# A change to a kernel

A Trainium2 kernel in Tile for eight cores. Each change is traced through the code before it is run; then its result is given, and at the end why.

## The inputs

From the reference program:

~~~python
D_MODEL = 1024
BATCH = 1
SEQ = 1024
DEPTH = 1
MEM_LEN = 256
SB_HEADS = 8
SB_HEAD_DIM = D_MODEL // 16
SB_WIDTH = SB_HEADS * SB_HEAD_DIM
SB_BLOCK = 128
RET_HEADS = 4
RET_QK_DIM = D_MODEL // 8
RET_V_DIM = 2 * RET_QK_DIM
RET_QK_WIDTH = RET_HEADS * RET_QK_DIM
RET_V_WIDTH = RET_HEADS * RET_V_DIM
RET_CHUNK = 128
ROPE_BASE = 10000.0
N_BRANCHES = 2
OFF_SB_Q = 0
OFF_SB_K = OFF_SB_Q + SB_WIDTH
OFF_SB_V = OFF_SB_K + SB_WIDTH
OFF_RET_Q = OFF_SB_V + SB_WIDTH
OFF_RET_K = OFF_RET_Q + RET_QK_WIDTH
OFF_RET_V = OFF_RET_K + RET_QK_WIDTH
OFF_RET_G = OFF_RET_V + RET_V_WIDTH
OFF_GATE = OFF_RET_G + RET_V_WIDTH
IN_WIDTH = OFF_GATE + N_BRANCHES * D_MODEL
MEM_HEADS = 4
MEM_HEAD_DIM = D_MODEL // MEM_HEADS
FFN_HIDDEN = -(-8 * D_MODEL // (3 * 256)) * 256
DN_ALPHA = (2.0 * DEPTH) ** 0.25
DN_BETA = (8.0 * DEPTH) ** -0.25
LN_EPS = 1e-5
kernel_name = "hybrid_stickbreak_retention_deepnorm"
_drawn_inputs = setup_float32
def setup_float32(seed: int = 0) -> dict:
    key = jax.random.key(0)
    ks = jax.random.split(key, 24)
    nrm = lambda k, shape: jax.random.normal(k, shape, jnp.float32)
    def dense(k, fan_in, fan_out, scale=1.0):
        return nrm(k, (DEPTH, fan_in, fan_out)) * (fan_in ** -0.5) * scale
    gain = lambda k: 1.0 + 0.02 * nrm(k, (DEPTH, D_MODEL))
    bias = lambda k, n: 0.02 * nrm(k, (DEPTH, n))
    col_scale = jnp.concatenate([
        jnp.ones((OFF_SB_V,), jnp.float32),
        jnp.full((SB_WIDTH,), DN_BETA, jnp.float32),
        jnp.ones((2 * RET_QK_WIDTH,), jnp.float32),
        jnp.full((RET_V_WIDTH,), DN_BETA, jnp.float32),
        jnp.ones((RET_V_WIDTH + N_BRANCHES * D_MODEL,), jnp.float32)])
    mem_kv_scale = jnp.concatenate([jnp.ones((D_MODEL,), jnp.float32),
                                    jnp.full((D_MODEL,), DN_BETA, jnp.float32)])
    return {
        "x": nrm(ks[0], (BATCH, SEQ, D_MODEL)),
        "mem": nrm(ks[1], (BATCH, MEM_LEN, D_MODEL)),
        "w_in": dense(ks[2], D_MODEL, IN_WIDTH) * col_scale,
        "b_gate": bias(ks[3], N_BRANCHES * D_MODEL),
        "w_sb_o": dense(ks[4], SB_WIDTH, D_MODEL),
        "w_ret_o": dense(ks[5], RET_V_WIDTH, D_MODEL),
        "w_mix_o": dense(ks[6], D_MODEL, D_MODEL, DN_BETA),
        "ln1_g": gain(ks[7]),
        "ln1_b": bias(ks[8], D_MODEL),
        "w_mem_q": dense(ks[9], D_MODEL, D_MODEL),
        "w_mem_kv": dense(ks[10], D_MODEL, 2 * D_MODEL) * mem_kv_scale,
        "w_mem_o": dense(ks[11], D_MODEL, D_MODEL, DN_BETA),
        "ln2_g": gain(ks[12]),
        "ln2_b": bias(ks[13], D_MODEL),
        "w_ffn_in": dense(ks[14], D_MODEL, 2 * FFN_HIDDEN, DN_BETA),
        "w_ffn_out": dense(ks[15], FFN_HIDDEN, D_MODEL, DN_BETA),
        "ln3_g": gain(ks[16]),
        "ln3_b": bias(ks[17], D_MODEL),
    }
def setup_float32(seed=0):
    import zlib
    import numpy as np
    out = dict(_drawn_inputs(seed))
    spreads = {}
    factors = {'b_gate': 38.346,
     'ln1_g': 7.769,
     'ln1_b': 8.092,
     'ln2_g': 7.929,
     'ln2_b': 7.542,
     'ln3_g': 8.162,
     'ln3_b': 8.212}
    for name, (base, spread) in spreads.items():
        noise = np.random.default_rng([zlib.crc32(name.encode()), seed]).standard_normal(out[name].shape)
        drawn = base * np.exp(spread * noise) if base else spread * noise
        out[name] = __import__('jax').numpy.asarray(drawn.astype(out[name].dtype))
    for name, factor in factors.items():
        out[name] = (out[name] * factor).astype(out[name].dtype)
    return out
def setup_inputs():
    return {k: jnp.asarray(v).astype(jnp.bfloat16) for k, v in setup_float32(0).items()}
~~~

## The kernel

This version passes the check below.

~~~python
import math
import ml_dtypes
import numpy as np
import concourse.bass as bass
from concourse import mybir
from concourse.libnrt import PhysicalAddress, get_dma_mask_from_physical, logical_to_physical_core_id
BF = mybir.dt.bfloat16
F32 = mybir.dt.float32
ACT = mybir.ActivationFunctionType
ALU = mybir.AluOpType
AX = mybir.AxisListType
ALPHA = 2.0 ** 0.25
EPS = 1e-5
GROUPS = [list(range(8))]
def input_shard_spec():
    return {}
def _chip(arm):
    base = arm.logical - arm.logical % 8
    return arm.logical % 8, [logical_to_physical_core_id(base + r, arm.node_id_4, trn_type="TRN2") for r in range(8)]
def _engines(src, dsts, per):
    free, got = 0xFFFF, {}
    for d in sorted(dsts, key=lambda d: bin(get_dma_mask_from_physical(src, d)).count("1")):
        ok = [e for e in range(16) if (free & get_dma_mask_from_physical(src, d)) >> e & 1][:per]
        assert len(ok) == per
        got[d] = sum(1 << e for e in ok)
        free &= ~got[d]
    return got
def _send_all(tc, cc, sem, pieces_of):
    for arm in tc.SwitchCoreId([mybir.EngineType.Pool]):
        rank, phys = _chip(arm)
        masks = _engines(phys[rank], phys, 2)
        transfers = []
        for r in range(8):
            pa = PhysicalAddress.from_phys(phys[r])
            transfers.append(bass.RemoteDMATransfer(
                dma_engine_mask=masks[phys[r]],
                pieces=[([a], [bass.Dst(b, rid=pa.rid, pnc=pa.pnc, write_sem=sem.sem)]) for a, b in pieces_of(rank, r)],
            ))
        cc.remote_dma_fused(transfers)
def _send_qk(tc, cc, sem, src, dst):
    for arm in tc.SwitchCoreId([mybir.EngineType.Pool]):
        rank, phys = _chip(arm)
        to = [phys[rank], phys[rank ^ 1]]
        masks = _engines(phys[rank], to, 8)
        cc.remote_dma_fused([bass.RemoteDMATransfer(
            dma_engine_mask=masks[d],
            pieces=[([src], [bass.Dst(dst[:, rank % 2, :], rid=PhysicalAddress.from_phys(d).rid, pnc=PhysicalAddress.from_phys(d).pnc, write_sem=sem.sem)])]) for d in to])
    cc.wait_inc(sem, 16, acquire=[dst[:]])
def _send_pair(tc, cc, sem, pieces):
    for arm in tc.SwitchCoreId([mybir.EngineType.Pool]):
        rank, phys = _chip(arm)
        peer = phys[rank ^ 1]
        pa = PhysicalAddress.from_phys(peer)
        cc.remote_dma_fused([bass.RemoteDMATransfer(
            dma_engine_mask=_engines(phys[rank], [peer], 8)[peer],
            pieces=[([a], [bass.Dst(b, rid=pa.rid, pnc=pa.pnc, write_sem=sem.sem)]) for a, b in pieces])])
    cc.wait_inc(sem, 8, acquire=[b for _, b in pieces])
def _consts():
    bf = ml_dtypes.bfloat16
    i = np.arange(128)
    ident = np.eye(128, dtype=np.float32)
    maskneg = np.where(i[None, :] >= i[:, None], -1e30, 0.0)
    mask01 = (i[None, :] >= i[:, None]).astype(np.float32)
    ones = np.ones((128, 128), np.float32)
    misc = np.concatenate([ident, maskneg, ones / 1024, ones / 256, ], 1).astype(bf)
    half = 64
    inv = (1.0 / (np.float32(10000.0) ** (np.arange(half, dtype=np.float32) / np.float32(half)))).astype(np.float32)
    ang = (np.arange(1024, dtype=np.float32)[:, None] * inv[None, :]).astype(np.float32)
    cos = np.cos(ang).T
    sin = np.sin(ang).T
    rope = np.concatenate([np.concatenate([cos, cos], 0), np.concatenate([sin, -sin], 0)], 1).astype(bf)
    lg = np.log1p(-np.exp2(-5.0 - np.arange(4, dtype=np.float64)))
    pos = np.arange(1024, dtype=np.float64)
    ksc = np.exp(lg[:, None] * (512.0 - pos)[None, :]) * (128.0 ** -0.5)
    ksc = ksc.reshape(4, 8, 128).transpose(0, 2, 1).astype(np.float32)
    isc = np.exp(lg[:, None] * (pos - 512.0)[None, :]).astype(bf)
    dec = np.where(mask01 > 0, np.exp(lg[:, None, None] * (i[None, None, :] - i[None, :, None])), 0.0) * (128.0 ** -0.5)
    return misc, rope, ksc, isc, dec.astype(np.float32)
def kernel(tc, ins, outs):
    nc = tc.nc
    out = outs[0]
    misc_np, rope_np, ksc_np, isc_np, dec_np = _consts()
    misc_d = nc.inline_tensor(misc_np, name="c_misc")
    rope_d = nc.inline_tensor(rope_np, name="c_rope")
    ksc_d = nc.inline_tensor(ksc_np, name="c_ksc")
    isc_d = nc.inline_tensor(isc_np, name="c_isc")
    dec_d = nc.inline_tensor(dec_np, name="c_dec")
    PE, AC = mybir.EngineType.PE, mybir.EngineType.Activation
    x = ins["x"][0]
    mem = ins["mem"][0]
    w_in = ins["w_in"][0]
    kt = lambda w: w.rearrange("(k p) c -> p k c", p=128)
    w_in_k = kt(w_in)
    pid = nc.sync.partition_id()
    head2 = pid // 2
    half = pid % 2
    tl = tc.sbuf_pool(name="tl", bufs=1)
    ra = tc.sbuf_pool(name="ringA", bufs=10)
    pp = tc.psum_pool(name="ps", bufs=1)
    with tl as tl, ra as ringA, pp as psp, tc.manual_schedule(engines={PE, AC, mybir.EngineType.SP, mybir.EngineType.Pool}):
        def ps(shape, dt=F32, tag="g", bufs=4):
            return psp.tile(shape, dt, name="ps", tag=tag, bufs=bufs)
        def slot(ring):
            return ring.tile([128, 8, 512], BF, name="wr", tag="wr")
        def load_cols(ring, w_k, c0, n=512):
            t = slot(ring)
            nc.sync.dma_start(out=t[:, :, 0:n], in_=w_k[:, :, c0:c0 + n])
            return t
        def load_after(ins_, load):
            tc.add_manual_dep(load.ins, ins_.ins.name, mybir.DependencyInfo(mybir.DependencyClass.Sync, mybir.DependencyReason.DATA), reason="an exchange first")
        def copy(e, out, in_):
            return nc.scalar.copy(out, in_) if e == "A" else nc.vector.tensor_copy(out, in_)
        def transpose_rows(dst, src, e):
            p = ps([128, 8, 128], BF, "t", 2)
            for k in range(8):
                nc.tensor.transpose(p[:, k, :], src[:, k * 128:(k + 1) * 128], ident)
            return copy(e, dst, p[:])
        def lin1(w, src, mn=4):
            p = ps([128, 4, 128])
            for m in range(mn):
                for k in range(8):
                    nc.tensor.matmul(p[:, m, :], w[:, k, m * 128:(m + 1) * 128], src[:, k, :], start=k == 0, stop=k == 7)
            return p
        def linT(dst_fn, wch, src, kn=8):
            for hf in range(len(wch)):
                p = ps([128, 4, 128])
                for m in range(4):
                    for k in range(kn):
                        nc.tensor.matmul(p[:, m, :], wch[hf][:, k, m * 128:(m + 1) * 128], src[:, k, :], start=k == 0, stop=k == kn - 1)
                dst_fn(hf, p)
        nc.scalar.preload_act_table_set("sigmoid_and_others")
        sbT = tl.tile([128, 4, 128], BF, name="sbT")
        rtT = tl.tile([128, 8, 128], BF, name="rtT")
        kv = tl.tile([128, 8, 512], BF, name="kv")
        gate = tl.tile([128, 16, 128], BF, name="gate")
        sg = tl.tile([128, 8, 128], BF, name="sg")
        xoT = tl.tile([128, 8, 128], BF, name="xoT")
        vT = tl.tile([128, 34], F32, name="vT")
        epsc = tl.tile([128, 1], F32, name="epsc")
        nc.gpsimd.memset(epsc[:], EPS)
        epsa = tl.tile([128, 1], F32, name="epsa")
        nc.gpsimd.memset(epsa[:], EPS / ALPHA ** 2)
        ln3 = tl.tile([128, 2, 1024], BF, name="ln3")
        misc = tl.tile([128, 4, 128], BF, name="misc")
        ident, maskneg, mean1024, mean256 = (misc[:, i, :] for i in range(4))
        IA = 1.0 / ALPHA
        with tc.sbuf_pool(name="p1", bufs=1) as p1:
            wgc = [p1.tile([128, 8, 128], BF, name="wgc%d" % t) for t in range(3)]
            xT = p1.tile([128, 8, 1024], BF, name="xT")
            wsbqk = p1.tile([128, 8, 2, 64], BF, name="wsbqk")
            wvv = p1.tile([128, 8, 192], BF, name="wvv")
            wrqk = p1.tile([128, 8, 128], BF, name="wrqk")
            krow = p1.tile([128, 8, 128], BF, name="krow")
            idle = krow[:, 0:4, :].rearrange("p a b -> p (a b)")
            nc.vector.memset(idle, 0.0)
            pw = ps([128, 512])
            def warm0(n):
                for _ in range(n):
                    nc.tensor.matmul(pw[:], idle[:, 0:128], idle, start=True, stop=True)
            warm0(13)
            def xT_in(r, n):
                nc.sync.dma_start_transpose(out=xT[:, :, r:r + n], in_=x[r:r + n, :])
            xT_in(0, 256)
            for t in range(2):
                nc.sync.dma_start(out=wsbqk[:, :, t, :], in_=w_in_k[:, :, bass.ds(pid * 64 + t * 512, 64)])
            xT_in(256, 256)
            nc.sync.dma_start(out=misc[:], in_=misc_d[:, :].rearrange("p (a b) -> p a b", b=128))
            nc.sync.dma_start(out=wvv[:, :, 0:64], in_=w_in_k[:, :, bass.ds(pid * 64 + 1024, 64)])
            nc.sync.dma_start(out=wvv[:, :, 64:192], in_=w_in_k[:, :, bass.ds(pid * 128 + 2560, 128)])
            xT_in(512, 256)
            xT_in(768, 256)
            nc.sync.dma_start_transpose(out=xoT[:], in_=x[bass.ds(pid * 128, 128), :])
            mslot = slot(ringA)
            wmkv = mslot[:, 0:4, :].rearrange("p a b -> p (a b)").rearrange("p (k t c) -> p k t c", k=8, t=2)
            memT = mslot[:, 4:8, :].rearrange("p a b -> p (a b)").rearrange("p (k c) -> p k c", k=8)
            nc.sync.dma_start_transpose(out=memT, in_=mem[:, :])
            nc.sync.dma_start(out=wrqk[:], in_=w_in_k[:, :, bass.ds(head2 * 128 + half * 512 + 1536, 128)])
            rope = p1.tile([128, 2, 1024], BF, name="rope")
            nc.sync.dma_start(out=rope[:], in_=rope_d[:, :].rearrange("p (a b) -> p a b", a=2))
            isc = p1.tile([128, 1024], BF, name="isc")
            nc.sync.dma_start(out=isc[:], in_=isc_d[bass.ds(head2, 1), :].broadcast_to([128, 1024]))
            dec = p1.tile([128, 128], F32, name="dec")
            nc.sync.dma_start(out=dec[:], in_=dec_d[bass.ds(head2, 1), :, :].rearrange("o p c -> (o p) c"))
            ksc = p1.tile([128, 8], F32, name="ksc")
            nc.sync.dma_start(out=ksc[:], in_=ksc_d[bass.ds(head2, 1), :, :].rearrange("o p c -> (o p) c"))
            vecs = tl.tile([34, 128], BF, name="vecs")
            nc.sync.dma_start(out=vecs[0:2, :], in_=ins["b_gate"][0].rearrange("(t a b) -> t a b", t=2, b=128)[:, bass.ds(pid, 1), :].rearrange("t o b -> (t o) b"))
            for i, nm in enumerate(("ln1_g", "ln1_b", "ln2_g", "ln2_b")):
                nc.sync.dma_start(out=vecs[2 + i * 8:10 + i * 8, :], in_=ins[nm][0].rearrange("(a b) -> a b", b=128))
            def load_gc(t):
                return nc.sync.dma_start(out=wgc[t][:], in_=w_in_k[:, :, bass.ds(pid * 128 + 3584 + t * 1024, 128)])
            load_gc(0)
            load_gc(1)
            qT = p1.tile([128, 1024], BF, name="qT")
            kT = p1.tile([128, 1024], BF, name="kT")
            nc.gpsimd.memset(qT[64:128, :], 0.0)
            nc.gpsimd.memset(kT[64:128, :], 0.0)
            vsb = p1.tile([128, 8, 64], BF, name="vsb")
            vrt = p1.tile([128, 8, 128], BF, name="vrt")
            def QK(r, n):
                p = ps([128, 512])
                for k in range(8):
                    nc.tensor.matmul(p[:, 0:n], wsbqk[:, k, :, :], xT[:, k, r:r + n], start=k == 0, stop=k == 7)
                nc.vector.tensor_scalar(qT[0:64, r:r + n], p[0:64, 0:n], 0.125, None, ALU.mult)
                nc.scalar.copy(kT[0:64, r:r + n], p[64:128, 0:n])
            def VV(r):
                p = ps([128, 2, 256])
                for j in range(2):
                    for k in range(8):
                        nc.tensor.matmul(p[:, j, 0:192], xT[:, k, (r + j) * 128:(r + j + 1) * 128], wvv[:, k, :], start=k == 0, stop=k == 7)
                nc.vector.tensor_copy(vsb[:, r:r + 2, :], p[:, :, 0:64])
                nc.scalar.copy(vrt[:, r:r + 2, :], p[:, :, 64:192])
            send_sb = p1.tile([64, 8, 128], BF, name="send_sb")
            send_rt = p1.tile([128, 8, 128], BF, name="send_rt")
            send_g = p1.tile([128, 3, 1024], BF, name="send_g")
            send_kv = p1.tile([128, 512], BF, name="send_kv")
            send_qk = p1.tile([128, 1024], BF, name="send_qk")
            W, WT = {}, {}
            def Z(i):
                K = (i + 1) * 128
                beta = p1.tile([128, 1024], BF, name="beta", bufs=3)
                rem = p1.tile([128, 1024], F32, name="rem", bufs=3)
                for c in range(0, K, 512):
                    n = min(512, K - c)
                    last = c + n == K
                    p = ps([128, 512], F32, "z", 2)
                    nc.tensor.matmul(p[:, 0:n], qT[:, i * 128:(i + 1) * 128], kT[:, c:c + n], start=True, stop=not last)
                    if last:
                        nc.tensor.matmul(p[:, n - 128:n], ident, maskneg, start=False, stop=True)
                    nc.scalar.activation(rem[:, c:c + n], p[:, 0:n], ACT.Sigmoid, scale=-1.0)
                    nc.scalar.activation(beta[:, c:c + n], p[:, 0:n], ACT.Sigmoid)
                R = p1.tile([128, 1024], BF, name="R", bufs=3)
                nc.gpsimd.memset(R[:, K - 1:K], 1.0)
                nc.vector.tensor_tensor_scan(R[:, K - 2::-1], rem[:, K - 1:0:-1], rem[:, K - 1:0:-1], 1.0, ALU.mult, ALU.min)
                if i < 4 or i > 5:
                    nc.gpsimd.tensor_tensor(beta[:, 0:K], beta[:, 0:K], R[:, 0:K], ALU.mult)
                else:
                    nc.vector.tensor_tensor(beta[:, 0:K], beta[:, 0:K], R[:, 0:K], ALU.mult)
                W[i] = beta
            def T(i, e):
                p = ps([128, 8, 128], BF, "t", 2)
                for j in range(i + 1):
                    nc.tensor.transpose(p[:, j, :], W[i][:, j * 128:(j + 1) * 128], ident)
                wT = p1.tile([128, 8, 128], BF, name="wT", bufs=2)
                WT[i] = wT
                return copy(e, wT[:, 0:i + 1, :], p[:, 0:i + 1, :])
            def PV(i):
                po = ps([64, 128])
                for j in range(i + 1):
                    nc.tensor.matmul(po[:], vsb[:, j, :], WT[i][:, j, :], start=j == 0, stop=j == i)
                nc.vector.tensor_copy(send_sb[:, i, :], po[:])
            rqk = p1.tile([128, 2, 1024], BF, name="rqk")
            rq, rk = rqk[:, 0, :], rqk[:, 1, :]
            rqs = p1.tile([128, 1024], BF, name="rqs")
            def RP(c):
                sl = slice(c * 512, (c + 1) * 512)
                p = ps([128, 512])
                for k in range(8):
                    nc.tensor.matmul(p[:], wrqk[:, k, :], xT[:, k, sl], start=k == 0, stop=k == 7)
                raw = p1.tile([128, 512], BF, name="rraw", bufs=2)
                nc.scalar.copy(raw[:], p[:])
                ta = p1.tile([128, 512], BF, name="ra", bufs=2)
                tb = p1.tile([128, 512], BF, name="rb", bufs=2)
                nc.vector.tensor_tensor(tb[0:64, :], raw[64:128, :], rope[64:128, 1, sl], ALU.mult)
                nc.vector.tensor_tensor(tb[64:128, :], raw[0:64, :], rope[0:64, 1, sl], ALU.mult)
                nc.vector.tensor_tensor(ta[:], raw[:], rope[:, 0, sl], ALU.mult)
                return nc.vector.tensor_tensor(send_qk[:, sl], ta[:], tb[:], ALU.add)
            def RQS():
                nc.vector.tensor_tensor(rqs[:], rq, isc[:], ALU.mult)
            st = p1.tile([128, 8, 128], BF, name="st")
            state = p1.tile([128, 7, 128], BF, name="state")
            def KR():
                p = ps([128, 8, 128], BF, "t", 2)
                for j in range(7):
                    nc.tensor.transpose(p[:, j, :], rk[:, j * 128:(j + 1) * 128], ident)
                nc.vector.tensor_tensor(krow[:, 0:7, :], p[:, 0:7, :], ksc[:, 0:7].unsqueeze(2).broadcast_to([128, 7, 128]), ALU.mult)
            def SD(h):
                p = ps([128, 4, 128])
                for a in range(4):
                    n = h * 4 + a
                    nc.tensor.matmul(p[:, a, :], rk[:, n * 128:(n + 1) * 128], rq[:, n * 128:(n + 1) * 128], start=True, stop=True)
                nc.vector.tensor_tensor(st[:, h * 4:h * 4 + 4, :], p[:], dec[:].unsqueeze(1).broadcast_to([128, 4, 128]), ALU.mult)
            def SN():
                for h in range(2):
                    ns = range(4) if h == 0 else range(4, 7)
                    p = ps([128, 4, 128])
                    for n in ns:
                        for j in range(n + 1):
                            nc.tensor.matmul(p[:, n % 4, :], krow[:, j, :], vrt[:, j, :], start=j == 0, stop=j == n)
                    nc.scalar.copy(state[:, ns[0]:ns[-1] + 1, :], p[:, 0:len(ns), :])
            def RO(h):
                p = ps([128, 4, 128])
                for a in range(4):
                    n = h * 4 + a
                    nc.tensor.matmul(p[:, a, :], vrt[:, n, :], st[:, n, :], start=True, stop=n == 0)
                    if n:
                        nc.tensor.matmul(p[:, a, :], state[:, n - 1, :], rqs[:, n * 128:(n + 1) * 128], start=False, stop=True)
                return copy("AV"[h], send_rt[:, h * 4:h * 4 + 4, :], p[:])
            def MK():
                p = ps([128, 512])
                for k in range(8):
                    nc.tensor.matmul(p[:, 0:256], wmkv[:, k, 0, :], memT[:, k, :], start=k == 0, stop=k == 7)
                for m in range(2):
                    for k in range(8):
                        nc.tensor.matmul(p[:, 256 + m * 128:384 + m * 128], memT[:, k, m * 128:(m + 1) * 128], wmkv[:, k, 1, :], start=k == 0, stop=k == 7)
                return nc.vector.tensor_copy(send_kv[:], p[:])
            def VECS():
                pv = ps([128, 64], BF, "t", 2)
                nc.tensor.transpose(pv[:, 0:34], vecs[:], ident[0:34, 0:34])
                nc.vector.tensor_copy(vT[:], pv[:, 0:34])
            def GT(t):
                for c in range(2):
                    sl = slice(c * 512, (c + 1) * 512)
                    p = ps([128, 512])
                    for k in range(8):
                        nc.tensor.matmul(p[:], wgc[t][:, k, :], xT[:, k, sl], start=k == 0, stop=k == 7)
                    if t:
                        nc.scalar.activation(send_g[:, t, sl], p[:], ACT.Sigmoid, bias=vT[:, t - 1:t])
                    else:
                        e = p1.tile([128, 512], F32, name="sgt")
                        nc.scalar.activation(e[:], p[:], ACT.Sigmoid)
                        nc.vector.tensor_tensor(send_g[:, t, sl], p[:], e[:], ALU.mult)
            QK(0, 256); warm0(2); Z(0); QK(256, 256); Z(1); Z(2); VV(0); Z(3); VV(2); T(0, "V"); T(1, "A"); PV(0); QK(512, 256); T(2, "V"); PV(1); QK(768, 256)
            Z(7); RP(0); T(3, "A"); PV(2); after_qk = RP(1)
            ca = tc.collective(replica_groups=GROUPS, shared_outs=[rqk[:], kv[:], sbT[:], rtT[:], sg[:], gate[:]], sems=5)
            cc = ca.__enter__()
            token = tl.tile([1, 1], F32, name="token")
            def sent():
                return nc.gpsimd.memset(token[:], 0.0)
            rows = lambda r: slice(r * 128, (r + 1) * 128)
            _send_qk(tc, cc, cc.sems[2], send_qk[:], rqk)
            w_mkv_k = kt(ins["w_mem_kv"][0])
            for t in range(2):
                i_ = nc.sync.dma_start(out=wmkv[:, :, t, :], in_=w_mkv_k[:, :, bass.ds(pid * 128 + t * 1024, 128)])
                load_after(sent(), i_) if t == 0 else None
            load_gc(2)
            wsbo_t = slot(ringA)
            wsbo = wsbo_t[:].rearrange("p (k h) c -> p k (h c)", h=2)
            nc.sync.dma_start(out=wsbo, in_=kt(ins["w_sb_o"][0]))
            Z(6); PV(3); VV(4); Z(5); VECS(); VV(6); T(7, "A"); GT(0); PV(7); Z(4); GT(1)
            _send_all(tc, cc, cc.sems[3], lambda rank, r: [
                (send_g[:, 0, rows(r)], sg[:, rank, :]), (send_g[:, 1, rows(r)], gate[:, rank, :])])
            cc.wait_inc(cc.sems[3], 16, acquire=[sg[:], gate[:, 0:8, :]])
            wro = [slot(ringA) for i in range(2)]
            load_after(sent(), nc.sync.dma_start(out=wro[0][:], in_=kt(ins["w_ret_o"][0])[:, :, 0:512]))
            T(6, "A"); KR(); RQS(); PV(6); SD(0); T(5, "A"); SD(1); SN(); PV(5); T(4, "A"); RO(0); PV(4); RO(1)
            _send_all(tc, cc, cc.sems[1], lambda rank, r: [
                (send_rt[:, r, :], rtT[:, rank, :]),
                (send_sb[:, r, :], sbT[(rank % 2) * 64:(rank % 2) * 64 + 64, rank // 2, :])])
            cc.wait_inc(cc.sems[1], 16, acquire=[sbT[:], rtT[:]])
            load_after(sent(), nc.sync.dma_start(out=wro[1][:], in_=kt(ins["w_ret_o"][0])[:, :, 512:1024]))
            wmix = [load_cols(ringA, kt(ins["w_mix_o"][0]), 0)]
            GT(2)
            nc.scalar.preload_act_table_set("natural_log_exp_and_others")
            _send_all(tc, cc, cc.sems[4], lambda rank, r: [(send_g[:, 2, rows(r)], gate[:, 8 + rank, :])])
            cc.wait_inc(cc.sems[4], 16, acquire=[gate[:, 8:16, :]])
            wmix.append(slot(ringA))
            load_after(sent(), nc.sync.dma_start(out=wmix[1][:], in_=kt(ins["w_mix_o"][0])[:, :, 512:1024]))
            wmq = [load_cols(ringA, kt(ins["w_mem_q"][0]), i * 512) for i in range(2)]
            MK()
            _send_all(tc, cc, cc.sems[0], lambda rank, r: [(send_kv[:], kv[:, rank, :])])
            cc.wait_inc(cc.sems[0], 16, acquire=[kv[:]])
            wmo = [slot(ringA) for i in range(2)]
            for i in range(2):
                i_ = nc.sync.dma_start(out=wmo[i][:], in_=kt(ins["w_mem_o"][0])[:, :, i * 512:(i + 1) * 512])
                load_after(sent(), i_) if i == 0 else None
            ca.__exit__(None, None, None)
        with tc.sbuf_pool(name="tl2", bufs=1, reuse_waits="tile") as tl2, tc.sbuf_pool(name="ringB", bufs=7, reuse_waits="tile") as ringB:
            def a2(name):
                return tl2.tile([128, 8, 128], BF, name=name, tag="a2", bufs=6)
            def f2(name, shape):
                return tl2.tile(shape, F32, name=name, tag="f2" + str(math.prod(shape) // 65536), bufs=3)
            hT = tl2.tile([128, 2, 11, 128], BF, name="hT")
            nc.sync.dma_start(out=ln3[:, 0, :], in_=ins["ln3_g"][0].partition_broadcast(128))
            nc.sync.dma_start(out=ln3[:, 1, :], in_=ins["ln3_b"][0].partition_broadcast(128))
            w_fi_k = kt(ins["w_ffn_in"][0])
            order = [ringB] * 7 + [ringA] * 2
            wfi = []
            def load_fi(g):
                n = 256 if g < 5 else 128
                t = slot(order[g])
                wfi.append(t)
                return [nc.sync.dma_start(out=t[:, :, a * n:(a + 1) * n], in_=w_fi_k[:, :, bass.ds(half * 1408 + a * 2816 + g * 256, n)]) for a in range(2)][0]
            wfi = []
            for g in range(4):
                load_fi(g)
            def rstd_of(dst, var, eps):
                nc.scalar.activation(dst, var, ACT.Ln, bias=eps[:])
                nc.scalar.activation(dst, dst, ACT.Exp, scale=-0.5)
            def residual(src):
                p = [ps([128, 512], F32, "z", 2) for _ in range(2)]
                for k in range(8):
                    o = slice((k % 4) * 128, (k % 4 + 1) * 128)
                    nc.tensor.matmul(p[k // 4][:, o], src[:, k, :], ident, start=k % 4 == 0, stop=False, skip_group_check=True)
                return p
            px = residual(xoT)
            rt2 = a2("rt2")
            nc.vector.tensor_tensor(rt2[:], rtT[:], rtT[:], ALU.mult)
            pm = ps([128, 4, 128])
            pq = ps([128, 4, 128])
            for src, p in ((rtT, pm), (rt2, pq)):
                for h in range(4):
                    for e in range(2):
                        nc.tensor.matmul(p[:, h, :], mean256, src[:, 2 * h + e, :], start=e == 0, stop=e == 1)
            msq = f2("msq", [128, 4, 128])
            nc.scalar.activation(msq[:], pm[:], ACT.Square)
            tn = tl2.tile([128, 4, 2, 128], F32, name="tn", tag="f4", bufs=2)
            bc2 = lambda a, n=4: a.unsqueeze(2).broadcast_to([128, n, 2, 128])
            r4 = rtT[:].rearrange("p (h e) c -> p h e c", e=2)
            nc.vector.tensor_tensor(tn[:], r4, bc2(pm[:]), ALU.subtract)
            var = f2("var", [128, 4, 128])
            nc.vector.tensor_tensor(var[:], pq[:], msq[:], ALU.subtract)
            rs = f2("rs", [128, 4, 128])
            rstd_of(rs[:], var[:], epsc)
            yr = a2("yr")
            tnf = tn[:].rearrange("p h e c -> p (h e) c")
            nc.vector.tensor_tensor(tnf, tnf, sg[:], ALU.mult)
            for hf in range(2):
                nc.vector.tensor_tensor(yr[:, 4 * hf:4 * hf + 4, :].rearrange("p (h e) c -> p h e c", e=2), tn[:, 2 * hf:2 * hf + 2], bc2(rs[:, 2 * hf:2 * hf + 2, :], 2), ALU.mult)
            mi = a2("mi")
            y_sb = tl2.tile([128, 8, 128], F32, name="ysb", tag="f4", bufs=2)
            linT(lambda hf, p: nc.vector.scalar_tensor_tensor(y_sb[:, hf * 4:(hf + 1) * 4, :], p[:], IA, gate[:, hf * 4:(hf + 1) * 4, :], ALU.mult, ALU.mult), [wsbo[:, :, 0:512], wsbo[:, :, 512:1024]], sbT, kn=4)
            def ret_out(hf, p):
                t = f2("rot", [128, 4, 128])
                for q in range(2):
                    s = slice(q * 2, q * 2 + 2)
                    ss = slice(hf * 4 + q * 2, hf * 4 + q * 2 + 2)
                    nc.vector.scalar_tensor_tensor(t[:, s, :], p[:, s, :], IA, gate[:, 8 + ss.start:8 + ss.stop, :], ALU.mult, ALU.mult)
                    nc.vector.tensor_tensor(mi[:, ss, :], y_sb[:, ss, :], t[:, s, :], ALU.add)
            linT(ret_out, wro, yr)
            def warm(n):
                p = ps([128, 512])
                for _ in range(n):
                    nc.tensor.matmul(p[:], ident, misc[:, 0:4, :], start=True, stop=True)
            def rows_mm(p, wch, src, ks, cs=(0, 1), last=False):
                for k in ks:
                    for c in cs:
                        nc.tensor.matmul(p[c][:], src[:, k, :], wch[c][:, k, :], start=False, stop=last and k == ks[-1], skip_group_check=True)
            def ln_stats(p, st6):
                mv = tl2.tile([128, 2], F32, name="mv")
                nc.vector.bn_aggr(mv[:], st6[:])
                rs = tl2.tile([128, 1], F32, name="rs3")
                rstd_of(rs[:], mv[:, 1:2], epsa)
                return mv, rs
            def rows_ln(dst, p, wch, src, gi, bi):
                st6 = tl2.tile([128, 2, nc.vector.BN_STATS_DIM], F32, name="st6")
                for c in range(2):
                    rows_mm(p, wch, src, (6, 7), (c,), True)
                    nc.vector.bn_stats(st6[:, c, :], p[c][:])
                warm(4)
                mv, rs = ln_stats(p, st6)
                nmr = tl2.tile([128, 1], F32, name="nmr")
                nc.vector.scalar_tensor_tensor(nmr[:], mv[:, 0:1], -1.0, rs[:], ALU.mult, ALU.mult)
                yb = a2("yb")[:].rearrange("p a b -> p (a b)")
                nc.vector.tensor_scalar(yb[:, 0:512], p[0][:], mv[:, 0:1], rs[:, 0:1], ALU.subtract, ALU.mult)
                nc.scalar.activation(yb[:, 512:1024], p[1][:], ACT.Identity, scale=rs[:, 0:1], bias=nmr[:, 0:1])
                for c in range(2):
                    t = ps([128, 4, 128], BF, "t", 2)
                    for m in range(4):
                        nc.tensor.transpose(t[:, m, :], yb[:, (c * 4 + m) * 128:(c * 4 + m + 1) * 128], ident)
                    for m in range(4):
                        k = c * 4 + m
                        g, b = vT[:, gi + k:gi + k + 1], vT[:, bi + k:bi + k + 1]
                        if c:
                            last = nc.scalar.activation(dst[:, k, :], t[:, m, :], ACT.Identity, scale=g, bias=b)
                        else:
                            nc.vector.tensor_scalar(dst[:, k, :], t[:, m, :], g, b, ALU.mult, ALU.add)
                return last
            KORD = (0, 4, 1, 5, 2, 6, 3, 7)
            def cols_mm(banks, per, w_of, src, after):
                M = len(banks) * per
                for k in KORD[:4]:
                    for m in range(M):
                        nc.tensor.matmul(banks[m // per][:, m % per, :], w_of(m, k), src[:, k, :], start=k == 0 and m % per == 0, stop=False, skip_group_check=True)
                for m in range(M):
                    for k in KORD[4:]:
                        nc.tensor.matmul(banks[m // per][:, m % per, :], w_of(m, k), src[:, k, :], start=False, stop=k == 7, skip_group_check=True)
                    after(m)
            x1T = a2("x1T")
            rows_mm(px, wmix, mi, range(6))
            rows_ln(x1T, px, wmix, mi, 2, 10)
            mq = a2("mq")
            P = a2("P")[:].rearrange("p (a b) c -> p a (b c)", b=2)
            pT = a2("pT")[:].rearrange("p (a b) c -> p a b c", b=2)
            oT = a2("oT")
            mx = tl2.tile([128, 4], F32, name="mx")
            nmx = tl2.tile([128, 4], F32, name="nmx")
            sm = tl2.tile([128, 4], F32, name="sm")
            rc = tl2.tile([128, 4], F32, name="rc")
            def scores(h):
                p = ps([128, 256])
                for d in range(2):
                    nc.tensor.matmul(p[:], mq[:, 2 * h + d, :], kv[:, 2 * h + d, 0:256], start=d == 0, stop=d == 1)
                hs = slice(h, h + 1)
                nc.vector.reduce_max(mx[:, hs], p[:], AX.X)
                nc.vector.tensor_scalar(nmx[:, hs], mx[:, hs], -0.0625, None, ALU.mult)
                pe = f2("pe", [128, 256])
                nc.scalar.activation(pe[:], p[:], ACT.Exp, bias=nmx[:, hs], scale=0.0625, accum_out=sm[:, hs])
                nc.vector.reciprocal(rc[:, hs], sm[:, hs])
                nc.vector.tensor_scalar(P[:, h, :], pe[:], rc[:, hs], None, ALU.mult)
            def probs_t(h):
                p = ps([128, 2, 128], BF, "t", 2)
                for m in range(2):
                    nc.tensor.transpose(p[:, m, :], P[:, h, m * 128:(m + 1) * 128], ident)
                copy("AV"[h % 2], pT[:, h, :, :], p[:])
            def mem_o(h):
                p = ps([128, 2, 128])
                for e in range(2):
                    for m in range(2):
                        nc.tensor.matmul(p[:, e, :], kv[:, 2 * h + e, 256 + m * 128:384 + m * 128], pT[:, h, m, :], start=m == 0, stop=m == 1)
                if h % 2:
                    nc.scalar.activation(oT[:, 2 * h:2 * h + 2, :], p[:], ACT.Copy, scale=IA)
                else:
                    nc.vector.tensor_scalar(oT[:, 2 * h:2 * h + 2, :], p[:], IA, None, ALU.mult)
            mqp = [ps([128, 2, 128]) for _ in range(4)]
            def mq_out(m):
                if m % 2:
                    copy("AV"[m // 2 % 2], mq[:, m - 1:m + 1, :], mqp[m // 2][:])
                if m in (3, 5):
                    scores((m - 3) // 2)
            cols_mm(mqp, 2, lambda m, k: wmq[m // 4][:, k, (m % 4) * 128:(m % 4 + 1) * 128], x1T, mq_out)
            px = residual(x1T)
            scores(2)
            probs_t(0)
            scores(3)
            probs_t(1)
            mem_o(0)
            mem_o(1)
            rows_mm(px, wmo, oT, range(4))
            probs_t(2)
            probs_t(3)
            mem_o(2)
            mem_o(3)
            rows_mm(px, wmo, oT, (4, 5))
            x2T = a2("x2T")
            rows_ln(x2T, px, wmo, oT, 18, 26)
            xpT = a2("xpT")
            got = [tl2.tile([128, 512], BF, name="got%d" % c) for c in range(2)]
            evs = [slot(ringA) for _ in range(2)]
            ev = [evs[c // 2][:].rearrange("p a b -> p (a b)")[:, (c % 2) * 2048:(c % 2 + 1) * 2048].rearrange("p (r f) -> p r f", r=8) for c in range(4)]
            cx = tc.collective(replica_groups=GROUPS, shared_outs=[xpT[:], got[0][:], got[1][:], evs[0][:], evs[1][:]], sems=7)
            cc = cx.__enter__()
            _send_pair(tc, cc, cc.sems[0], [(x2T[:], xpT[:])])
            load_after(sent(), load_fi(4))
            load_fi(5)
            wfo = []
            for g in range(3):
                n = 4 if g < 2 else 3
                t = slot(order[6 + g])
                tv = t[:].rearrange("p (a h) c -> p a (h c)", h=2)
                nc.sync.dma_start(out=tv[:, 0:n, :], in_=ins["w_ffn_out"][0][bass.ds(half * 1408 + g * 512, n * 128), :].rearrange("(k p) c -> p k c", p=128))
                wfo.append(tv)
            def ffn_act(o, g, p, n=2):
                t = tl2.tile([128, 2, 128], F32, name="fsi", bufs=2)
                nc.scalar.activation(t[:, 0:n, :], p[:, 0:n, :], ACT.Silu)
                nc.vector.scalar_tensor_tensor(hT[:, o, 2 * g:2 * g + n, :], t[:, 0:n, :], IA, p[:, n:2 * n, :], ALU.mult, ALU.mult)
            nc.scalar.preload_act_table_set("silu_and_others")
            for o, src in ((0, x2T), (1, xpT)):
                pf = [ps([128, 4, 128]) for _ in range(2)]
                cols_mm(pf, 4, lambda m, k: wfi[m // 4][:, k, (m % 4) * 128:(m % 4 + 1) * 128], src, lambda m: ffn_act(o, m // 4, pf[m // 4]) if m % 4 == 3 else None)
                for g in range(2, 6):
                    ffn_act(o, g, lin1(wfi[g], src, 4 if g < 5 else 2), 2 if g < 5 else 1)
            nc.scalar.preload_act_table_set("natural_log_exp_and_others")
            py = residual(x2T)
            pp_ = [ps([128, 512]) for _ in range(2)]
            part = [tl2.tile([128, 512], BF, name="part%d" % c) for c in range(2)]
            def ffn_out(o, p, c, ks, first, last):
                for k in ks:
                    nc.tensor.matmul(p[c][:], hT[:, o, k, :], wfo[k // 4][:, k % 4, c * 512:(c + 1) * 512], start=first and k == 0, stop=last and k == ks[-1], skip_group_check=True)
            for c in range(2):
                ffn_out(1, pp_, c, range(11), True, True)
                cs = slice(c * 512, (c + 1) * 512)
                copy("VA"[c], part[c][:], pp_[c][:])
                _send_pair(tc, cc, cc.sems[1 + c], [(part[c][:], got[c][:])])
            st6 = tl2.tile([128, 4, nc.vector.BN_STATS_DIM], F32, name="st6q")
            Q = [slice(q * 256, q * 256 + 256) for q in range(4)]
            pq_ = lambda q: py[q // 2][:, Q[q % 2]]
            def out_q(q, ks):
                for k in ks:
                    nc.tensor.matmul(pq_(q), hT[:, 0, k, :], wfo[k // 4][:, k % 4, Q[q]], start=False, stop=False, skip_group_check=True)
                nc.tensor.matmul(pq_(q), ident, got[q // 2][:, Q[q % 2]], start=False, stop=True, skip_group_check=True)
            ffn_out(0, py, 0, range(11), False, False)
            ffn_out(0, py, 1, range(4), False, False)
            nc.tensor.matmul(py[0][:], ident, got[0][:], start=False, stop=True, skip_group_check=True)
            for q in range(2):
                nc.vector.bn_stats(st6[:, q, :], pq_(q))
            for q in (2, 3):
                out_q(q, range(4, 11))
                nc.vector.bn_stats(st6[:, q, :], pq_(q))
            mv, rs3 = ln_stats(py, st6)
            yo = a2("yo")[:].rearrange("p a b -> p (a b)")
            nmr = tl2.tile([128, 1], F32, name="nmr")
            yz = tl2.tile([128, 256], F32, name="yz")
            nc.vector.scalar_tensor_tensor(yz[:], pq_(0), mv[:, 0:1], ln3[:, 0, Q[0]], ALU.subtract, ALU.mult)
            nc.vector.scalar_tensor_tensor(nmr[:], mv[:, 0:1], -1.0, rs3[:], ALU.mult, ALU.mult)
            nc.vector.scalar_tensor_tensor(yo[:, Q[0]], yz[:], rs3[:, 0:1], ln3[:, 1, Q[0]], ALU.mult, ALU.add)
            for q in (1, 2, 3):
                yn = tl2.tile([128, 256], BF, name="yn", bufs=2)
                nc.scalar.activation(yn[:], pq_(q), ACT.Identity, scale=rs3[:, 0:1], bias=nmr[:, 0:1])
                nc.vector.tensor_tensor(yn[:], yn[:], ln3[:, 0, Q[q]], ALU.mult)
                nc.vector.tensor_tensor(yo[:, Q[q]], yn[:], ln3[:, 1, Q[q]], ALU.add)
            for arm in tc.SwitchCoreId([mybir.EngineType.Pool]):
                rank, phys = _chip(arm)
                if rank == 0:
                    n = sum(bin(get_dma_mask_from_physical(phys[r], phys[0])).count("1") for r in range(1, 8))
                    for c in range(4):
                        cc.wait_inc(cc.sems[3 + c], n, acquire=[ev[c]])
                else:
                    pa = PhysicalAddress.from_phys(phys[0])
                    for c in range(4):
                        cc.remote_dma_fused([bass.RemoteDMATransfer(
                            dma_engine_mask=get_dma_mask_from_physical(phys[rank], phys[0]),
                            pieces=[([yo[:, Q[c]]], [bass.Dst(ev[c][:, rank, :], rid=pa.rid, pnc=pa.pnc, write_sem=cc.sems[3 + c].sem)])])])
            cx.__exit__(None, None, None)
            with tc.If(pid == 0):
                for c in range(4):
                    nc.sync.dma_start(out=out[0].rearrange("(r p) f -> p r f", p=128)[:, 1:8, Q[c]], in_=ev[c][:, 1:8, :])
                    if c == 1:
                        nc.sync.dma_start(out=out[0, 0:128, :], in_=yo)
~~~

## The check

Each version is built for the chip and then run in the instruction-level simulator with its race detector on. The run must end, and the outputs must be finite and agree with the reference within bounds. A version can fail by a data race, a semaphore race, a deadlock, NaN or inf, wrong values, a read of memory that it has not written, or a refusal by the build. The simulator fills memory that was never written with NaN and refuses most reads of bytes that still belong to an earlier tile. Tile gives a tile its slot at its first write; tiles of one tag take their slots in the order in which the code first writes them, while other ready work may be reordered; a deadlock over slots is found when the kernel is built.

## Change 1, to the kernel above

~~~diff
--- before.py
+++ after.py
@@ -161,22 +161,23 @@
             def xT_in(r, n):
                 nc.sync.dma_start_transpose(out=xT[:, :, r:r + n], in_=x[r:r + n, :])
             xT_in(0, 256)
+            pid_a = nc.scalar.partition_id()
             for t in range(2):
-                nc.sync.dma_start(out=wsbqk[:, :, t, :], in_=w_in_k[:, :, bass.ds(pid * 64 + t * 512, 64)])
+                nc.scalar.dma_start(out=wsbqk[:, :, t, :], in_=w_in_k[:, :, bass.ds(pid_a * 64 + t * 512, 64)])
+            nc.scalar.dma_start(out=wvv[:, :, 0:64], in_=w_in_k[:, :, bass.ds(pid_a * 64 + 1024, 64)])
+            nc.scalar.dma_start(out=wvv[:, :, 64:192], in_=w_in_k[:, :, bass.ds(pid_a * 128 + 2560, 128)])
             xT_in(256, 256)
             nc.sync.dma_start(out=misc[:], in_=misc_d[:, :].rearrange("p (a b) -> p a b", b=128))
-            nc.sync.dma_start(out=wvv[:, :, 0:64], in_=w_in_k[:, :, bass.ds(pid * 64 + 1024, 64)])
-            nc.sync.dma_start(out=wvv[:, :, 64:192], in_=w_in_k[:, :, bass.ds(pid * 128 + 2560, 128)])
             xT_in(512, 256)
             xT_in(768, 256)
+            nc.sync.dma_start(out=wrqk[:], in_=w_in_k[:, :, bass.ds(head2 * 128 + half * 512 + 1536, 128)])
+            rope = p1.tile([128, 2, 1024], BF, name="rope")
+            nc.sync.dma_start(out=rope[:], in_=rope_d[:, :].rearrange("p (a b) -> p a b", a=2))
             nc.sync.dma_start_transpose(out=xoT[:], in_=x[bass.ds(pid * 128, 128), :])
             mslot = slot(ringA)
             wmkv = mslot[:, 0:4, :].rearrange("p a b -> p (a b)").rearrange("p (k t c) -> p k t c", k=8, t=2)
             memT = mslot[:, 4:8, :].rearrange("p a b -> p (a b)").rearrange("p (k c) -> p k c", k=8)
             nc.sync.dma_start_transpose(out=memT, in_=mem[:, :])
-            nc.sync.dma_start(out=wrqk[:], in_=w_in_k[:, :, bass.ds(head2 * 128 + half * 512 + 1536, 128)])
-            rope = p1.tile([128, 2, 1024], BF, name="rope")
-            nc.sync.dma_start(out=rope[:], in_=rope_d[:, :].rearrange("p (a b) -> p a b", a=2))
             isc = p1.tile([128, 1024], BF, name="isc")
             nc.sync.dma_start(out=isc[:], in_=isc_d[bass.ds(head2, 1), :].broadcast_to([128, 1024]))
             dec = p1.tile([128, 128], F32, name="dec")
@@ -281,13 +282,17 @@
                     nc.tensor.matmul(p[:, a, :], rk[:, n * 128:(n + 1) * 128], rq[:, n * 128:(n + 1) * 128], start=True, stop=True)
                 nc.vector.tensor_tensor(st[:, h * 4:h * 4 + 4, :], p[:], dec[:].unsqueeze(1).broadcast_to([128, 4, 128]), ALU.mult)
             def SN():
+                sums = p1.tile([128, 1024], F32, name="rem", bufs=3)
+                sn = sums[:].rearrange("p (n c) -> p n c", c=128)
                 for h in range(2):
                     ns = range(4) if h == 0 else range(4, 7)
                     p = ps([128, 4, 128])
                     for n in ns:
-                        for j in range(n + 1):
-                            nc.tensor.matmul(p[:, n % 4, :], krow[:, j, :], vrt[:, j, :], start=j == 0, stop=j == n)
-                    nc.scalar.copy(state[:, ns[0]:ns[-1] + 1, :], p[:, 0:len(ns), :])
+                        nc.tensor.matmul(p[:, n % 4, :], krow[:, n, :], vrt[:, n, :], start=True, stop=True)
+                    nc.scalar.copy(sn[:, ns[0]:ns[-1] + 1, :], p[:, 0:len(ns), :])
+                for n in range(1, 7):
+                    nc.gpsimd.tensor_tensor(sn[:, n, :], sn[:, n, :], sn[:, n - 1, :], ALU.add)
+                nc.scalar.copy(state[:], sn[:, 0:7, :])
             def RO(h):
                 p = ps([128, 4, 128])
                 for a in range(4):
@@ -303,7 +308,7 @@
                 for m in range(2):
                     for k in range(8):
                         nc.tensor.matmul(p[:, 256 + m * 128:384 + m * 128], memT[:, k, m * 128:(m + 1) * 128], wmkv[:, k, 1, :], start=k == 0, stop=k == 7)
-                return nc.vector.tensor_copy(send_kv[:], p[:])
+                return nc.scalar.copy(send_kv[:], p[:])
             def VECS():
                 pv = ps([128, 64], BF, "t", 2)
                 nc.tensor.transpose(pv[:, 0:34], vecs[:], ident[0:34, 0:34])
@@ -320,8 +325,8 @@
                         e = p1.tile([128, 512], F32, name="sgt")
                         nc.scalar.activation(e[:], p[:], ACT.Sigmoid)
                         nc.vector.tensor_tensor(send_g[:, t, sl], p[:], e[:], ALU.mult)
-            QK(0, 256); warm0(2); Z(0); QK(256, 256); Z(1); Z(2); VV(0); Z(3); VV(2); T(0, "V"); T(1, "A"); PV(0); QK(512, 256); T(2, "V"); PV(1); QK(768, 256)
-            Z(7); RP(0); T(3, "A"); PV(2); after_qk = RP(1)
+            QK(0, 256); warm0(1); Z(0); VV(0); QK(256, 256); Z(1); VV(2); Z(2); Z(3); QK(512, 256); T(0, "V"); T(1, "A"); PV(0); QK(768, 256); T(2, "V"); PV(1); VV(4)
+            Z(7); T(3, "A"); PV(2); RP(0); Z(6); PV(3); VV(6); RP(1)
             ca = tc.collective(replica_groups=GROUPS, shared_outs=[rqk[:], kv[:], sbT[:], rtT[:], sg[:], gate[:]], sems=5)
             cc = ca.__enter__()
             token = tl.tile([1, 1], F32, name="token")
@@ -337,13 +342,13 @@
             wsbo_t = slot(ringA)
             wsbo = wsbo_t[:].rearrange("p (k h) c -> p k (h c)", h=2)
             nc.sync.dma_start(out=wsbo, in_=kt(ins["w_sb_o"][0]))
-            Z(6); PV(3); VV(4); Z(5); VECS(); VV(6); T(7, "A"); GT(0); PV(7); Z(4); GT(1)
+            VECS(); Z(5); T(7, "A"); GT(0); PV(7); Z(4); T(6, "A"); GT(1)
             _send_all(tc, cc, cc.sems[3], lambda rank, r: [
                 (send_g[:, 0, rows(r)], sg[:, rank, :]), (send_g[:, 1, rows(r)], gate[:, rank, :])])
             cc.wait_inc(cc.sems[3], 16, acquire=[sg[:], gate[:, 0:8, :]])
             wro = [slot(ringA) for i in range(2)]
             load_after(sent(), nc.sync.dma_start(out=wro[0][:], in_=kt(ins["w_ret_o"][0])[:, :, 0:512]))
-            T(6, "A"); KR(); RQS(); PV(6); SD(0); T(5, "A"); SD(1); SN(); PV(5); T(4, "A"); RO(0); PV(4); RO(1)
+            KR(); RQS(); PV(6); SN(); SD(0); T(5, "A"); SD(1); PV(5); T(4, "A"); RO(0); PV(4); RO(1)
             _send_all(tc, cc, cc.sems[1], lambda rank, r: [
                 (send_rt[:, r, :], rtT[:, rank, :]),
                 (send_sb[:, r, :], sbT[(rank % 2) * 64:(rank % 2) * 64 + 64, rank // 2, :])])
@@ -357,14 +362,6 @@
             wmix.append(slot(ringA))
             load_after(sent(), nc.sync.dma_start(out=wmix[1][:], in_=kt(ins["w_mix_o"][0])[:, :, 512:1024]))
             wmq = [load_cols(ringA, kt(ins["w_mem_q"][0]), i * 512) for i in range(2)]
-            MK()
-            _send_all(tc, cc, cc.sems[0], lambda rank, r: [(send_kv[:], kv[:, rank, :])])
-            cc.wait_inc(cc.sems[0], 16, acquire=[kv[:]])
-            wmo = [slot(ringA) for i in range(2)]
-            for i in range(2):
-                i_ = nc.sync.dma_start(out=wmo[i][:], in_=kt(ins["w_mem_o"][0])[:, :, i * 512:(i + 1) * 512])
-                load_after(sent(), i_) if i == 0 else None
-            ca.__exit__(None, None, None)
         with tc.sbuf_pool(name="tl2", bufs=1, reuse_waits="tile") as tl2, tc.sbuf_pool(name="ringB", bufs=7, reuse_waits="tile") as ringB:
             def a2(name):
                 return tl2.tile([128, 8, 128], BF, name=name, tag="a2", bufs=6)
@@ -403,23 +400,32 @@
                     for e in range(2):
                         nc.tensor.matmul(p[:, h, :], mean256, src[:, 2 * h + e, :], start=e == 0, stop=e == 1)
             msq = f2("msq", [128, 4, 128])
-            nc.scalar.activation(msq[:], pm[:], ACT.Square)
-            tn = tl2.tile([128, 4, 2, 128], F32, name="tn", tag="f4", bufs=2)
-            bc2 = lambda a, n=4: a.unsqueeze(2).broadcast_to([128, n, 2, 128])
-            r4 = rtT[:].rearrange("p (h e) c -> p h e c", e=2)
-            nc.vector.tensor_tensor(tn[:], r4, bc2(pm[:]), ALU.subtract)
             var = f2("var", [128, 4, 128])
-            nc.vector.tensor_tensor(var[:], pq[:], msq[:], ALU.subtract)
-            rs = f2("rs", [128, 4, 128])
-            rstd_of(rs[:], var[:], epsc)
+            rs = a2("rs")
+            tn = a2("tn")
             yr = a2("yr")
-            tnf = tn[:].rearrange("p h e c -> p (h e) c")
-            nc.vector.tensor_tensor(tnf, tnf, sg[:], ALU.mult)
+            e2 = lambda a: a.rearrange("p (h e) c -> p h e c", e=2)
+            bc2 = lambda a: a.unsqueeze(2).broadcast_to([128, 2, 2, 128])
             for hf in range(2):
-                nc.vector.tensor_tensor(yr[:, 4 * hf:4 * hf + 4, :].rearrange("p (h e) c -> p h e c", e=2), tn[:, 2 * hf:2 * hf + 2], bc2(rs[:, 2 * hf:2 * hf + 2, :], 2), ALU.mult)
+                h2, h4 = slice(2 * hf, 2 * hf + 2), slice(4 * hf, 4 * hf + 4)
+                nc.scalar.activation(msq[:, h2, :], pm[:, h2, :], ACT.Square)
+                nc.vector.tensor_tensor(var[:, h2, :], pq[:, h2, :], msq[:, h2, :], ALU.subtract)
+                nc.scalar.activation(var[:, h2, :], var[:, h2, :], ACT.Ln, bias=epsc[:])
+                nc.scalar.activation(rs[:, h2, :], var[:, h2, :], ACT.Exp, scale=-0.5)
+                nc.vector.tensor_tensor(e2(tn[:, h4, :]), e2(rtT[:, h4, :]), bc2(pm[:, h2, :]), ALU.subtract)
+                nc.vector.tensor_tensor(tn[:, h4, :], tn[:, h4, :], sg[:, h4, :], ALU.mult)
+                nc.vector.tensor_tensor(e2(yr[:, h4, :]), e2(tn[:, h4, :]), bc2(rs[:, h2, :]), ALU.mult)
             mi = a2("mi")
             y_sb = tl2.tile([128, 8, 128], F32, name="ysb", tag="f4", bufs=2)
             linT(lambda hf, p: nc.vector.scalar_tensor_tensor(y_sb[:, hf * 4:(hf + 1) * 4, :], p[:], IA, gate[:, hf * 4:(hf + 1) * 4, :], ALU.mult, ALU.mult), [wsbo[:, :, 0:512], wsbo[:, :, 512:1024]], sbT, kn=4)
+            MK()
+            _send_all(tc, cc, cc.sems[0], lambda rank, r: [(send_kv[:], kv[:, rank, :])])
+            cc.wait_inc(cc.sems[0], 16, acquire=[kv[:]])
+            wmo = [slot(ringA) for i in range(2)]
+            for i in range(2):
+                i_ = nc.sync.dma_start(out=wmo[i][:], in_=kt(ins["w_mem_o"][0])[:, :, i * 512:(i + 1) * 512])
+                load_after(sent(), i_) if i == 0 else None
+            ca.__exit__(None, None, None)
             def ret_out(hf, p):
                 t = f2("rot", [128, 4, 128])
                 for q in range(2):
~~~

### Trace

1. The diff, hunk by hunk.
 - Input loads: `wsbqk` and `wvv` move to the ACT queue with `pid_a`; `wrqk` and `rope` load earlier.
 - `SN`: an F32 `sums` tile in tag `rem` (3 bufs), one matmul per chunk, a GpSimd prefix sum and a final ACT copy into `state`.
 - `MK`: evacuation goes from VectorE to ScalarE.
 - Front schedule: `VV`, `QK`, `Z`, `T`, `PV` and `RP` reordered before the first collective; `after_qk` gone.
 - Middle schedule: `VECS` first, `T(6, "A")` earlier, `SN` before `SD`.
 - `MK()`, the `kv` exchange on `cc.sems[0]`, the `wmo` loads and `ca.__exit__` leave the `p1` block.
 - Retention norm: halves by `hf`; `rs` and `tn` become bf16 tiles of tag `a2`.
 - The removed block lands after the `sbT` `linT`, inside `tl2` and `ringB`.

2. ACT loads. Are they legal, and do they endanger the transposes on SP? They are plain bf16 copies. The Trainium skill (DMA page) allows plain DMAs on HWDGE from SP or ACT and says a transpose beside ordinary DMAs needs nothing. All transposing DMAs stay on SP. `pid_a` is read on the engine that uses it. Each column range matches the old one: 64 columns at `pid_a * 64 + t * 512`, 64 at +1024, 128 at +2560. Closed.

3. `SN` sums. Old `state[n]` was the sum over j = 0..n of `krow[j]ᵀ vrt[j]`. New: `sn[0]` is product 0; n=1 adds `sn[0]` to `sn[1]`; n=3 adds the sum 0..2; n=6 adds the sum 0..5. Each GpSimd operand is SBUF F32, never PSUM. For h=0 chunks 0..3 are copied to `sn[:, 0:4]`; for h=1 chunks 4..6 use `n % 4` = 0..2 and go to `sn[:, 4:7]`. Column 7 is neither written nor read, because the final copy takes `sn[:, 0:7, :]`. Each matmul has `start=True, stop=True` on its own columns, and none is reopened for accumulation, so clearing the bank's bits harms nothing. Does the `rem` slot come free? Every `Z` precedes `SN`, and the slot's earlier user is read only by its scan. Closed.

4. `beta`, 3 bufs, under the new front order. Z(0), Z(1), Z(2) fill slots 0, 1, 2. Z(3) needs slot 0, last read by T(0) on PE, and PE reaches T(0) after Z(3) and QK(512). Can ACT, held at Z(3)'s `beta` write, block T(0)? PE runs Z(3)'s matmul into one of two `z` banks, then QK(512) into one `g` bank; earlier `g` evacuations precede Z(3) on ACT. T(0) needs W[0], made before that, and copies on VectorE. PE gets there and slot 0 frees. Later: Z(7) takes slot 1 after T(1), Z(6) slot 2 after T(2), Z(5) slot 0 after T(3), Z(4) slot 1 after T(7). No cycle.

5. `wT`, 2 bufs. Order: T(0), T(1), PV(0), T(2), PV(1), T(3), PV(2), PV(3), T(7), PV(7), T(6), PV(6), T(5), PV(5), T(4), PV(4). No third `wT` is needed before an old one is read. `vsb` rows: PV(3) needs 0..3 from VV(0) and VV(2); PV(7) needs all, and VV(4) and VV(6) come earlier. `vrt` is complete before `SN`. `vT` is written by VECS before GT(1). Closed.

6. Norm halves. Tag `a2`, 6 bufs, in first-write order: rt2, rs, tn, yr, mi, yb, then x1T takes rt2's slot, mq rs's, P tn's, pT yr's, oT mi's. Each old tile's last read precedes its successor on the relevant path. `msq` and `var` keep tag `f21`. `e2(tn[:, h4, :])` is [128, 2, 2, 128], matching `bc2(pm[:, h2, :])`. Each subtraction has one PSUM input. The bf16 roundings of `tn` and `rs` are relative errors of ordinary bf16 size. Closed.

7. `ringA`, 10 bufs: mslot 1, wsbo 2, wro 3 and 4, wmix 5 and 6, wmq 7 and 8, wmo 9 and 10. `mslot` holds `wmkv` and `memT`, and `ringA` outlives `p1`, so MK's inputs remain.

8. MK's output. Its definition is untouched: `send_kv = p1.tile([128, 512], BF, name="send_kv")`. Its only writer is `nc.scalar.copy(send_kv[:], p[:])`, and its only reader is the send `(send_kv[:], kv[:, rank, :])`. Both now come after the `with tc.sbuf_pool(name="p1", bufs=1) as p1` block has ended. Did anything write it inside `p1`? No line did; MK was called once. As a slot is given at the first write, this tile of a closed pool takes its slot while `tl2` and `ringB` are in use.

9. Can those pools lie elsewhere? `p1` in KiB: wgc 6, xT 16, beta 6, rem 12, R 6, send_g 6, rope 4, rqk 4, wT 4 and the rest, together over 90. `tl2` and `ringB`: 7 x 8 = 56 for the ring, 12 for `a2`, 6 for `f21`, 8 for `f4`, 5.5 for `hT` and more, also near 90. `ringA` is 80, and `tl` adds about 30. Against about 208 KiB usable both cannot be resident, so `tl2` and `ringB` reuse `p1`'s bytes, as `reuse_waits="tile"` indicates.

10. What orders the reuse? A tile's release depends on all of its accessors. `send_kv`'s release therefore depends on MK's copy and the Pool send. Tiles given `p1`'s bytes need the releases there. PE and ACT are in `manual_schedule`, so their code order holds: PE has the `mean256` matmuls on `rt2`, then the `sbT` `linT`, then MK; ACT has `msq`, `Ln` and `Exp` before MK's copy. If the new region waits for `p1`'s tiles, `rt2` or `msq` waits for `send_kv`'s release, which waits for MK, which stands behind those instructions on PE and ACT. That is a cycle.

11. Could per-tile waiting avoid it? Only if `send_kv`'s bytes are shared solely with tiles first written after MK. `ringB` loads `load_fi(0..3)` precede MK in the code on SP, also manually ordered, and the `wmo` loads behind them wait on `sent()`, after the send. If one of those slots overlaps, SP stalls until MK. A slot for `send_kv` still has to come from a closed pool. If the release instead ended at the pool's exit, the copy would land on live tiles unordered: a race or foreign bytes. The exact placement code is not printed.

12. `ca` also stays open across the end of `p1`, so the sources `send_qk`, `send_g`, `send_rt` and `send_sb` are freed before its exit. Whether their reads are tracked is not printed; this ranks below step 8.

13. Weighing. The arithmetic and schedule changes close. The fault is `send_kv`, owned by `p1` but first written after `p1` ends. By the release rule this is most likely a slot cycle that the build finds: the successor's space needs `send_kv` released, and MK stands behind the successor's instructions. A builder refusal of a closed pool's tile comes next, then a race on the reused bytes.

Verdict before the run: it deadlocks (chance of passing: 6 in 100).

### Result

The version deadlocked.

~~~text
concourse.bass_interp.DeadlockException: Deadlock detected!
Core 0, ins I-2773, BassTilePoolBoundary (release boundary of pool p1) from kernel.py::147 deadlocked waiting for instruction I-3087, InstRemoteDMAHostgenTriggerAnt from kernel.py::39 to complete in instruction I-2773
Core 0, ins I-2773, BassTilePoolBoundary (release boundary of pool p1) from kernel.py::147 deadlocked waiting for instruction I-3314, InstRemoteDMAHostgenTriggerAnt from kernel.py::39 to complete in instruction I-2773
Core 0, ins I-2773, BassTilePoolBoundary (release boundary of pool p1) from kernel.py::147 deadlocked waiting for instruction I-3241, InstRemoteDMAHostgenTriggerAnt from kernels/tile_own_0ac975af4c
~~~

## Trying a fix

Step 8 found this fault. On core 0, I-2773, the release boundary of pool p1 (line 147), waits for I-3087, I-3314 and, before the text is cut, I-3241; the first two name line 39, `_send_all`'s trigger. Their higher numbers are likely arms of the moved `send_kv` send.

~~~diff
--- before.py
+++ after.py
@@ -215,5 +215,5 @@
             send_rt = p1.tile([128, 8, 128], BF, name="send_rt")
             send_g = p1.tile([128, 3, 1024], BF, name="send_g")
-            send_kv = p1.tile([128, 512], BF, name="send_kv")
+            send_kv = tl.tile([128, 512], BF, name="send_kv")
             send_qk = p1.tile([128, 1024], BF, name="send_qk")
             W, WT = {}, {}
~~~

`tl` outlives both blocks, so the boundary of `p1` no longer depends on the late send, while MK and its exchange stay where the change put them. The other inputs of MK lie in `ringA`. The 1 KiB moves from `p1` to `tl`, neutral in the first phase; the second comes to about 205 of 208 KiB. The remaining risk is the collective staying open across the end of `p1`, or a second fault in the reordered code. Chance of passing: 82 in 100.

The patched version passed the check.

The passing run confirms that `send_kv` in `p1` was the whole fault the check saw; the patched version was not run on a chip. It does not test the reading of the three numbers as arms of one send, which stays inferred: the moved kv send is the only `_send_all` call after the `p1` block, and the third line is cut before its line number. The patch cures the fault and keeps MK late; it gives up 1 KiB of `tl` for the rest of the kernel. Allocating the tile in `tl2`, open when MK runs, is another place, untested.

## Why change 1 failed

A pool's release boundary waits for every access to its tiles, later ones included. The message and the one-tile repair bear this out together. The message prints only that half of the cycle; which work on the reused bytes closes the other half is not printed. Before the change, `MK()` and the kv send stood inside the `p1` block, so no use of a `p1` tile came after that boundary.

On a chip. The build stops while the instructions are being ordered, so no program exists and nothing reaches a chip.

The trace in hindsight. The verdict was right. Steps 8 and 10 decided it. Step 9 is off twice: "`tl` adds about 30" is about 24.4 KiB before the patch, and `tl2` with `ringB`, "near 90", comes to about 99 KiB. With `p1` near 103 and `ringA` 80 the total still far exceeds 208, so reuse stands. Step 12's doubt did not come true: the patched version also keeps `ca` open across the end of `p1` and passes. Steps 10 and 11 rested partly on unprinted release and placement code; the message names a pool boundary. The race and the refusal in step 13 did not come first.

To carry over. When a block of work moves past the end of a pool, list each tile it reads, writes or sends and confirm that the tile's pool is still open, above all when manually ordered engines must first fill tiles that reuse that pool's bytes.
